# A change to a kernel

A Trainium2 kernel in Tile. Each change is traced through the code before it is run; then its result is given, and at the end why.

## The inputs

From the reference program:

~~~python
D_MODEL = 1024
BATCH = 1
SEQ = 256
DEPTH = 1
HEAD_DIM = 64
N_HEADS_FOX = 8
N_HEADS_MOBA = 8
FOX_WIDTH = N_HEADS_FOX * HEAD_DIM
MOBA_WIDTH = N_HEADS_MOBA * HEAD_DIM
MIX_WIDTH = FOX_WIDTH + MOBA_WIDTH
IN_WIDTH = 3 * FOX_WIDTH + 3 * MOBA_WIDTH + N_HEADS_FOX
Q_BLOCK = 128
MOBA_BLOCK = 256
MOBA_TOPK = 3
MOBA_Q_CHUNK = 64
NUM_BUCKETS = 32
MAX_DISTANCE = 128
N_EXPERTS = 32
TOP_K = 4
D_EXPERT = D_MODEL
SWIGLU_LIMIT = 7.0
SWIGLU_ALPHA = 1.702
EXPERT_ROW_BLOCK = 128
RMS_EPS = 1e-6
D_FF = 2816
F_GROUPS = 4
F_GROUP_CH = 128
F_WIDTH = F_GROUPS * F_GROUP_CH
DA_HEADS = 4
DA_HEAD_DIM = 64
DA_V_DIM = 2 * DA_HEAD_DIM
QK_WIDTH = DA_HEADS * 2 * DA_HEAD_DIM
V_WIDTH = DA_HEADS * DA_V_DIM
GATE_WIDTH = 2 * D_MODEL
IN_WIDTH_2 = F_WIDTH + 2 * QK_WIDTH + V_WIDTH + GATE_WIDTH
REL_BUCKETS = 32
REL_MAX_DIST = 128
NORM_EPS = 1e-6
SUBLN_EPS = 1e-5
_drawn_inputs = setup_inputs
def setup_inputs(seed=0):
    out = dict(first_inputs(seed))
    for name, value in second_inputs(seed + 1).items():
        if name != "x":
            out[name + "_2"] = value
    return out
def setup_inputs(seed=0):
    import zlib
    import numpy as np
    out = dict(_drawn_inputs(seed))
    spreads = {}
    factors = {'g_post_ffn': 3.39,
     'b_router': 2.841,
     'b_gate_up': 8.0,
     'b_down': 8.0,
     'ffn1_norm_2': 6.884,
     'mix_norm_2': 4.402,
     'lambda_q2_2': 37.52,
     'lambda_k2_2': 200.0,
     'subln_g_2': 179.325,
     'ffn2_norm_2': 29.562,
     'final_norm_2': 22.516,
     'rel_bias_2': 7.101,
     'lambda_k1_2': 4.118}
    for name, (base, spread) in spreads.items():
        noise = np.random.default_rng([zlib.crc32(name.encode()), seed]).standard_normal(out[name].shape)
        drawn = base * np.exp(spread * noise) if base else spread * noise
        out[name] = jnp.asarray(drawn.astype(out[name].dtype))
    for name, factor in factors.items():
        out[name] = (out[name] * factor).astype(out[name].dtype)
    return out
~~~

## The kernel

This version passes the check below. Parts that the changes do not touch are left out, as marked.

~~~python
import numpy as np
from contextlib import ExitStack
import concourse.bass as bass
import concourse.tile as tile
from concourse import mybir
import concourse._compat as _compat
def _quiet(msg, *args, **kwargs):
    pass
_compat.warn_once_per_call_stack = _quiet
_compat.log.warn_once_per_call_stack = _quiet
try:
    bass.log.warn_once_per_call_stack = _quiet
except Exception:
    pass
F32 = mybir.dt.float32
F32R = mybir.dt.float32r
BF = mybir.dt.bfloat16
I32 = mybir.dt.int32
U8 = mybir.dt.uint8
AF = mybir.ActivationFunctionType
OP = mybir.AluOpType
ET = mybir.EngineType
PSUM = bass.MemoryType.PSUM
AX = mybir.AxisListType
T, D, KD = 256, 1024, 8
NE, SL = 32, 64
FF, NFF = 2816, 22
RING = 6
NEG = -1.0e30
BIG = 1.0e6
_V = {}
# ... lines 32 to 38 left out
NVEC = _n
def _consts():
    p = np.arange(128)
    ident = np.eye(128)
    ones = np.ones((128, 128))
    iota = np.tile(np.arange(64), 2)[None, :] + np.zeros((128, 1))
# ... lines 45 to 74 left out
BID_THR = [1, 2, 3, 4, 5, 6, 7, 8, 12, 16, 23, 32, 46, 64, 91]
OVERFLOW_IFS = True
def build(tc, A, out, dbg=None):
# ... lines 78 to 81 left out
    keep = ctx.enter_context(tc.tile_pool(name="keep", bufs=1))
    rings = []
    def open_ring(n):
        cm = tc.tile_pool(name=f"ring{len(rings)}", bufs=n, reuse_waits="tile")
        rings.append({"cm": cm, "pool": cm.__enter__(), "cap": n, "live": []})
    def close_ring():
        rings.pop()["cm"].__exit__(None, None, None)
    open_ring(4)
    open_ring(RING - 4)
    dram = ctx.enter_context(tc.tile_pool(name="scratch", bufs=1, space=bass.MemoryType.DRAM))
    def dump(name, t):
        if name in dbg:
            nc.sync.dma_start(dbg[name], t)
    xT = keep.tile([128, KD, T], F32, name="xT")
    vecs = keep.tile([128, NVEC], F32, name="vecs")
    c1 = keep.tile([128, 416], F32, name="c1")
    nc.sync.dma_start(vecs, A["vecs"])
    nc.sync.dma_start(c1, A["c1"])
    ident, ones, iota, sel3 = c1[:, 0:128], c1[:, 128:256], c1[:, 256:384], c1[:, 384:416]
    def V(name, j=None):
        a, b = _V[name]
        return vecs[:, a:b] if j is None else vecs[:, a + j:a + j + 1]
    plan = []
    def add(key, src, cols=4096, parts=128):
        plan.append((key, src, cols, parts))
# ... lines 107 to 125 left out
    def plan_ffn(n):
        for c in range(11):
            add((n, "gu", c), A[n + "_gu"][c])
            if c % 2 == 0:
                k0 = 2 * c
                nk = min(4, NFF - k0)
                add((n, "dn", c // 2), A[n + "_wd"][128 * k0:128 * (k0 + nk), :].rearrange("(k p) f -> p k f", p=128),
                    1024 * nk)
# ... lines 134 to 144 left out
    tiles = {}
    state = {"issued": 0, "done": set()}
    first2 = index["ffn1", "gu", 0]
    def fill():
        while state["issued"] < len(plan):
# ... lines 150 to 163 left out
            t = rg["pool"].tile([128, 4096], F32, name="ring")
# ... lines 165 to 169 left out
            state["issued"] += 1
    def chunk(key):
        return tiles[index[key]]
    def release(key):
        i = index[key]
        tiles.pop(i)
        state["done"].add(i)
        fill()
    def split(pool, src, shape, tag, bufs, pattern=None):
        hi = pool.tile(shape, F32R, name=tag + "h", bufs=bufs)
        lo = pool.tile(shape, F32R, name=tag + "l", bufs=bufs)
        nc.scalar.activation(hi, src, AF.Copy)
        nc.vector.tensor_tensor(lo, src, hi.bitcast(F32), op=OP.subtract)
        return hi, lo
    class Stream:
        def __init__(self, pool, pieces, bufs):
            self.pool, self.pieces, self.bufs = pool, pieces, bufs
            self.made, self.used, self.t = 0, 0, {}
        def _make(self, n):
            while self.made < min(n, len(self.pieces)):
# ... lines 190 to 193 left out
                hi = self.pool.tile([128, 512], F32R, name="wh", bufs=self.bufs)
                lo = self.pool.tile([128, 512], F32R, name="wl", bufs=self.bufs)
# ... lines 196 to 206 left out
        def get(self):
            self._make(self.used + 1)
            self.used += 1
            return self.t.pop(self.used - 1)
        def ahead(self, n=None):
            self._make(self.used + (n or self.bufs - 1))
    def cols(key, kk=KD, tiles_=4):
        out_ = []
        for j in range(tiles_):
            for h in range(kk // 4):
                out_.append((key, lambda c, j=j, h=h: c.rearrange("p (k n) -> p k n", k=kk)[
                    :, 4 * h:4 * h + 4, 128 * j:128 * j + 128], j == tiles_ - 1 and h == kk // 4 - 1))
        return out_
    def krows(key, nk, n=512):
        m = n // 512
        return [(key, lambda c, i=i: c[:, 512 * i:512 * i + 512], i == nk * m - 1) for i in range(nk * m)]
    def mm3(o, wh, wl, mh, ml, start, stop):
        nc.tensor.matmul(o, lhsT=wh, rhs=mh, start=start, stop=False, skip_group_check=True)
        nc.tensor.matmul(o, lhsT=wh, rhs=ml, start=False, stop=False, skip_group_check=True)
        nc.tensor.matmul(o, lhsT=wl, rhs=mh, start=False, stop=stop, skip_group_check=True)
    def rstd_of(pool, ps_sum, n, eps, newton, tags=("rsv", "rsr")):
        v = pool.tile([128, T], F32, name=tags[0], bufs=1)
        nc.vector.tensor_scalar(v, ps_sum, 1.0 / n, eps, op0=OP.mult, op1=OP.add)
        r = pool.tile([128, T], F32, name=tags[1], bufs=1)
        nc.scalar.activation(r, v, AF.Ln)
        nc.scalar.activation(r, r, AF.Exp, scale=-0.5)
        if newton:
            a = pool.tile([128, T], F32, name="sq", bufs=3)
            nc.vector.scalar_tensor_tensor(a, r, -0.5, v, op0=OP.mult, op1=OP.mult)
            nc.vector.tensor_mul(a, a, r)
            nc.vector.scalar_tensor_tensor(r, a, 1.5, r, op0=OP.add, op1=OP.mult)
        return r
    LNEXP = "natural_log_exp_and_others"
    nc.scalar.preload_act_table_set(LNEXP)
    fa = ExitStack()
    pa = fa.enter_context(tc.tile_pool(name="pa", bufs=1, side="right"))
    ps = fa.enter_context(tc.tile_pool(name="psa", bufs=2, space=PSUM))
    c2 = pa.tile([128, 1036], F32, name="c2")
    mask, tri, strict = c2[:, 0:256], c2[:, 256:768], c2[:, 768:896]
    sel16, ab, flip = c2[:, 896:904], c2[:, 904:908], c2[:, 908:1036]
    oh = pa.tile([32, 384], F32, name="st", bufs=2)
    rb = pa.tile([32, 8], F32, name="rb")
    wr = keep.tile([128, KD, NE], F32, name="wr")
    wf = pa.tile([128, KD, 128], F32, name="vb")
    nc.gpsimd.memset(wf, 0.0)
    nc.sync.dma_start(xT, A["xT"])
    def small():
        for i in range(2):
            nc.sync.dma_start(wf[:, :, 8 * i:8 * i + 8], A["win_f"])
        nc.sync.dma_start(c2, A["c2"][:, 0:1036])
        nc.sync.dma_start(oh, A["c2"][0:32, 1036:1420])
        nc.sync.dma_start(rb, A["rel_bias"])
        nc.sync.dma_start(wr, A["w_router"].rearrange("(k p) e -> p k e", p=128))
    state["small"] = small
    fill()
    cs32 = pa.tile([128, KD, 32], F32, name="cs32")
    nc.vector.memset(cs32, 0.0)
    sg = pa.tile([128, KD], F32, name="sg")
# ... lines 265 to 268 left out
    def sumsq_tile(pool, pst, src, k, n=KD, eng="act"):
        sq = pool.tile([128, T], F32, name="sq", bufs=3)
        nc.scalar.activation(sq, src, AF.Square)
        nc.tensor.matmul(pst, lhsT=ones, rhs=sq, start=(k == 0), stop=(k == n - 1), skip_group_check=True)
    pss = ps.tile([128, T], F32, name="mm")
# ... lines 274 to 276 left out
    xr = pa.tile([128, KD, T], F32, name="qkb")
    for k in range(KD):
        nc.vector.tensor_mul(xr[:, k], xT[:, k], rs)
    mod = keep.tile([128, 48], F32, name="mod")
    ada_row = {}
    def ada(j):
        ada_a(j)
        ada_b(j)
    def ada_a(j):
        w = chunk(("ada", j))
        p = ps.tile([128, 512], F32, name="mm")
        for r in range(2):
            for g in range(4):
                k = 4 * r + g
                nc.tensor.matmul(p[32 * g:32 * g + 32], lhsT=cs32[:, k], rhs=w[:, 512 * k:512 * k + 512],
                                 start=(r == 0), stop=(r == 1), skip_group_check=True)
        release(("ada", j))
        ada_row[j] = pa.tile([128, 512], F32, name="row", bufs=1)
        nc.vector.tensor_copy(ada_row[j], p)
    def ada_b(j):
        row = ada_row.pop(j)
        pm = ps.tile([128, 4], F32, name="mm")
        for i in range(4):
            nc.tensor.matmul(pm[:, i:i + 1], lhsT=row[:, 128 * i:128 * i + 128], rhs=ones[:, 0:1],
                             start=True, stop=True)
        b0 = _V["b_ada"][0] + 4 * j
        nc.vector.tensor_add(mod[:, 4 * j:4 * j + 4], pm, vecs[:, b0:b0 + 4])
    for j in range(4):
        ada(j)
    def gain(name, sc0, g):
        a = keep.tile([128, KD], F32, name=name)
        nc.vector.scalar_tensor_tensor(a, mod[:, sc0:sc0 + 8], 1.0, V(g), op0=OP.add, op1=OP.mult)
        return a
    gm = gain("gm", 8, "g_pre_mix")
    biasM = keep.tile([128, 8, T], F32, name="bias8")
    def moba_table():
        pb = ps.tile([8, 384], F32, name="mm")
        nc.tensor.matmul(pb, lhsT=rb, rhs=oh, start=True, stop=True)
        tb = pa.tile([8, 384], F32, name="row", bufs=1)
        nc.vector.tensor_copy(tb, pb)
        tbd = dram.tile([8, 384], F32, name="tbd")
        nc.gpsimd.dma_start(tbd, tb)
        tap = tbd[:, :]
        nc.gpsimd.dma_start(biasM, bass.AP(tensor=tap.tensor, offset=tap.offset, ap=[[1, 128], [384, 8], [1, T]]))
    def moba_flip(i):
        p = ps.tile([128, 2, T], F32, name="mm")
        nc.tensor.matmul(p, lhsT=flip, rhs=biasM[:, 2 * i:2 * i + 2], start=True, stop=True)
        nc.vector.tensor_tensor(biasM[:, 2 * i:2 * i + 2], p, mask[:, None, :].to_broadcast([128, 2, T]), op=OP.add)
    qk, qT, kT, vt = {}, {}, {}, {}
    def proj_out(n):
        qk[n] = pa.tile([128, 2, 4, T], F32, name="qk" + n)
        qT[n], kT[n] = qk[n][:, 0], qk[n][:, 1]
        vt[n] = pa.tile([128, 2, 512], F32, name="v" + n)
# ... lines 330 to 339 left out
    ws = Stream(pa, pieces, 4)
    def proj_tile(st, p, bh, bl, kk=KD):
        for h in range(kk // 4):
            wh, wl = st.get()
            for i in range(4):
                k = 4 * h + i
                s = slice(128 * i, 128 * i + 128)
                mm3(p, wh[:, s], wl[:, s], bh[:, k], bl[:, k], k == 0, k == kk - 1)
            st.ahead()
    def proj_tok(st, pool, bh, bl):
        p = [pool.tile([128, 512], F32, name="mm") for _ in range(2)]
        for k in range(KD):
            wh, wl = st.get()
            for tt in range(2):
                s = slice(128 * tt, 128 * tt + 128)
                mm3(p[tt], bh[:, k, s], bl[:, k, s], wh, wl, k == 0, k == KD - 1)
            st.ahead()
        return p
    bg = keep.tile([96, 3072], BF, name="bg")
    def expert_bias():
        b = chunk(("bexp",))
        for i in range(12):
            s = slice(256 * i, 256 * i + 256)
            nc.gpsimd.tensor_copy(bg[0:96, s], b[0:96, s])
            r = pa.tile([96, 256], F32, name="cumS", bufs=2)
            for g in (32, 64):
                nc.gpsimd.tensor_tensor(r[g:g + 32], b[g:g + 32, s], bg[g:g + 32, s], op=OP.subtract)
                nc.gpsimd.tensor_copy(bg[g:g + 32, s], r[g:g + 32])
                if g == 64:
                    nc.gpsimd.tensor_tensor(r[g:g + 32], r[g:g + 32], bg[g:g + 32, s], op=OP.subtract)
                    nc.gpsimd.tensor_copy(bg[g:g + 32, s], r[g:g + 32])
    def q_tile(n, j):
        p = ps.tile([128, T], F32, name="mm")
        proj_tile(ws, p, hh, hl)
        nc.scalar.activation(qT[n][:, j], p, AF.Copy, scale=0.125)
    def k_tile(n, j):
        p = ps.tile([128, T], F32, name="mm")
        proj_tile(ws, p, hh, hl)
        nc.vector.tensor_copy(kT[n][:, j], p)
    hh = pa.tile([128, KD, T], F32R, name="big_h")
    hl = pa.tile([128, KD, T], F32R, name="big_l")
    for k in range(KD):
        nc.scalar.activation(hh[:, k], xr[:, k], AF.Identity, bias=mod[:, k:k + 1], scale=gm[:, k:k + 1])
        t = pa.tile([128, T], F32, name="sq", bufs=3)
# ... lines 384 to 393 left out
    pf = ps.tile([128, T], F32, name="mm")
    proj_tile(ws, pf, hh, hl)
    z = pa.tile([16, T], F32, name="z")
    az = pa.tile([16, T], F32, name="sq", bufs=3)
    lfT = pa.tile([128, 2, 16], F32, name="lfT")
    cum = {}
    cumB = pa.tile([16, T], F32, name="cumB")
    nc.vector.tensor_scalar(z, pf[0:16], V("b_forget")[0:16], None, op0=OP.add)
    nc.vector.scalar_tensor_tensor(az, z, -1.0, z, op0=OP.mult, op1=OP.max)
    nc.scalar.activation(az, az, AF.Exp, scale=-1.0)
    nc.vector.tensor_scalar(az, az, 1.0, None, op0=OP.add)
    nc.scalar.activation(az, az, AF.Ln)
    nc.vector.scalar_tensor_tensor(z, z, 0.0, az, op0=OP.min, op1=OP.subtract)
    def forget_sums():
        p = ps.tile([128, 2, 16], F32, name="sc", bufs=2)
        for tt in range(2):
            nc.tensor.transpose(p[:, tt], z[:, 128 * tt:128 * tt + 128], ident[0:16, 0:16])
        nc.vector.tensor_copy(lfT, p)
        pc = ps.tile([16, T], F32, name="sc", bufs=2)
        for tt in range(2):
            nc.tensor.matmul(pc, lhsT=lfT[:, tt], rhs=tri[:, T * tt:T * tt + T], start=(tt == 0), stop=(tt == 1))
        cum["A"] = pa.tile([16, T], F32, name="z")
        nc.vector.tensor_scalar(cum["A"], pc, ab[0:16, 0:1], ab[0:16, 1:2], op0=OP.mult, op1=OP.add)
        nc.vector.tensor_scalar(cumB, pc, ab[0:16, 2:3], ab[0:16, 3:4], op0=OP.mult, op1=OP.add)
    for tt, p in enumerate(proj_tok(ws, ps, hh, hl)):
# ... lines 419 to 421 left out
    PT = {}
    def head(h):
        return ("a", h) if h < 8 else ("b", h - 8)
    def scores(h):
        n, hd = head(h)
        r0, tl = 64 * (hd % 2), hd // 2
        q, k = qT[n], kT[n]
        p = ps.tile([128, 384], F32, name="sc", bufs=2)
        fox = n == "a"
        if fox:
            cs = pa.tile([16, T], F32, name="cumS", bufs=2)
            nc.gpsimd.tensor_scalar(cs, cum["A"], sel16[0:16, hd:hd + 1], None, op0=OP.mult)
        for c0, c1_ in ((0, 128), (128, 384)):
            qs, ks = slice(c0, c0 + 128), slice(0, c1_ - c0)
            nc.tensor.matmul(p[:, c0:c1_], lhsT=q[r0:r0 + 64, tl, qs], rhs=k[r0:r0 + 64, tl, ks],
                             start=True, stop=not fox, skip_group_check=True)
            if fox:
                nc.tensor.matmul(p[:, c0:c1_], lhsT=cs[:, qs], rhs=cumB[:, ks], start=False, stop=True,
                                 skip_group_check=True)
        s = pa.tile([128, 384], F32, name="s", bufs=2)
        nm = pa.tile([128, 2], F32, name="nm", bufs=2)
        sm = pa.tile([128, 2], F32, name="sm", bufs=4)
        b = mask if fox else biasM[:, hd]
        for i, (c0, c1_, b0) in enumerate(((0, 128, 128), (128, 384, 0))):
            nc.vector.tensor_tensor_reduce(out=s[:, c0:c1_], in0=p[:, c0:c1_], in1=b[:, b0:256], scale=-1.0,
                                           scalar=3.0e38, op0=OP.add, op1=OP.min, accum_out=nm[:, i:i + 1])
            nc.scalar.activation(s[:, c0:c1_], s[:, c0:c1_], AF.Exp, bias=nm[:, i:i + 1], scale=-1.0,
                                 accum_out=sm[:, i:i + 1])
        nc.vector.reciprocal(sm, sm)
        PT[h] = (s, sm)
    pmix, st_ = {}, {}
    def trans(h):
        s, _ = PT[h]
        pt = ps.tile([128, 384], F32, name="pt", bufs=1)
        for i in range(3):
            nc.tensor.transpose(pt[:, 128 * i:128 * i + 128], s[:, 128 * i:128 * i + 128], ident)
        st_[h] = pa.tile([128, 384], F32, name="st", bufs=2)
        if h % 2:
            nc.scalar.activation(st_[h], pt, AF.Copy)
        else:
            nc.vector.tensor_copy(st_[h], pt)
    def pv(h):
        n, hd = head(h)
        _, sm = PT.pop(h)
        st = st_.pop(h)
        if h % 2 == 0:
            pmix[h // 2] = (ps.tile([128, 2, 128], F32, name="mix", bufs=1),
                            pa.tile([128, 2, 128], F32, name="mix", bufs=4))
        pm_, mx = pmix[h // 2]
        o = slice(64 * (h % 2), 64 * (h % 2) + 64)
        v = vt[n][:, :, 64 * hd:64 * hd + 64]
        nc.tensor.matmul(pm_[:, 0, o], lhsT=st[:, 0:128], rhs=v[:, 0], start=True, stop=True, skip_group_check=True)
        nc.tensor.matmul(pm_[:, 1, o], lhsT=st[:, 128:256], rhs=v[:, 0], start=True, stop=False,
                         skip_group_check=True)
        nc.tensor.matmul(pm_[:, 1, o], lhsT=st[:, 256:384], rhs=v[:, 1], start=False, stop=True,
                         skip_group_check=True)
        for i in range(2):
            nc.vector.tensor_scalar(mx[:, i, o], pm_[:, i, o], sm[:, i:i + 1], None, op0=OP.mult)
    def mixT(j):
        _, mx = pmix.pop(j)
        pt = ps.tile([128, T], F32, name="vv", bufs=2)
        for i in range(2):
            nc.tensor.transpose(pt[:, 128 * i:128 * i + 128], mx[:, i], ident)
        nc.scalar.activation(mh[:, j], pt, AF.Copy)
        nc.vector.tensor_tensor(ml[:, j], pt, mh[:, j].bitcast(F32), op=OP.subtract)
    proj_out("b")
    mh = ml = None
    pvb = None
    for h in range(17):
        if h < 16:
            scores(h)
        if h == 8:
            mh = pa.tile([128, KD, T], F32R, name="big_h")
            ml = pa.tile([128, KD, T], F32R, name="big_l")
            expert_bias()
        if h < 8:
            (q_tile if h < 4 else k_tile)("b", h % 4)
            if h >= 1:
                trans(h - 1)
            if h == 0:
                pvb = [ps.tile([128, 512], F32, name="vv", bufs=2) for _ in range(2)]
            wh, wl = ws.get()
            for tt in range(2):
                t_ = slice(128 * tt, 128 * tt + 128)
                mm3(pvb[tt], hh[:, h, t_], hl[:, h, t_], wh, wl, h == 0, h == 7)
            ws.ahead()
# ... lines 508 to 510 left out
            if h in (2, 3, 4, 5):
                moba_flip(h - 2)
        else:
            if h > 8:
                ada_b(h - 5)
# ... lines 516 to 518 left out
            if h in (8, 9, 10, 11, 12, 13, 15):
                mixT(min(h - 8, 6))
            if h == 16:
                release(("bexp",))
# ... lines 523 to 527 left out
    gtm = keep.tile([128, KD], F32, name="gtm")
    nc.vector.tensor_mul(gtm, mod[:, 16:24], V("g_post_mix"))
    gf = gain("gf", 32, "g_pre_ffn")
    gtf = keep.tile([128, KD], F32, name="gtf")
    nc.vector.tensor_mul(gtf, mod[:, 40:48], V("g_post_ffn"))
    ys = pa.tile([128, KD, T], F32, name="qka")
    pss = ps.tile([128, T], F32, name="sc", bufs=2)
    late = []
    for nt in range(KD):
        p = ps.tile([128, T], F32, name="mm")
        proj_tile(ws, p, mh, ml)
        sq = pa.tile([128, T], F32, name="sq", bufs=3)
# ... lines 540 to 542 left out
        if nt:
            nc.tensor.matmul(pss, lhsT=ones, rhs=late.pop(0), start=(nt == 1), stop=False, skip_group_check=True)
    nc.tensor.matmul(pss, lhsT=ones, rhs=late.pop(0), start=False, stop=True, skip_group_check=True)
    rs = rstd_of(pa, pss, D, 1e-6, True)
    pss = ps.tile([128, T], F32, name="sc", bufs=2)
# ... lines 548 to 553 left out
    h2 = pa.tile([128, KD, T], F32, name="qkb")
    for k in range(KD):
        t = pa.tile([128, T], F32, name="sq", bufs=3)
        nc.vector.tensor_mul(t, xT[:, k], rs)
        nc.scalar.activation(h2[:, k], t, AF.Identity, bias=mod[:, 24 + k:25 + k], scale=gf[:, k:k + 1])
    posm = keep.tile([128, 2, NE], F32, name="posm")
    gate = keep.tile([128, 2, NE], F32, name="gate")
    cnt = keep.tile([1, NE], I32, name="cnt")
    pl = ps.tile([128, 2, NE], F32, name="mm")
    for tt in range(2):
        for k in range(KD):
            nc.tensor.matmul(pl[:, tt], lhsT=h2[:, k, 128 * tt:128 * tt + 128], rhs=wr[:, k], start=(k == 0),
                             stop=(k == KD - 1), skip_group_check=True)
    lg = pa.tile([128, 2, NE], F32, name="lg")
    nc.vector.tensor_tensor(lg, pl, V("b_router")[:, None, :].to_broadcast([128, 2, NE]), op=OP.add)
    m8 = pa.tile([128, 2, 8], F32, name="m8")
    lr = pa.tile([128, 2, NE], F32, name="lr")
    mk = pa.tile([128, 2, NE], F32, name="mk")
    nm2 = pa.tile([128, 2], F32, name="nm2")
    gs = pa.tile([128, 2], F32, name="gs")
    for tt in range(2):
        nc.vector.max(m8[:, tt], lg[:, tt])
        nc.vector.tensor_scalar(nm2[:, tt:tt + 1], m8[:, tt, 0:1], -1.0, None, op0=OP.mult)
        nc.vector.memset(m8[:, tt, 4:8], 3.0e38)
        nc.vector.match_replace(out=lr[:, tt], in_to_replace=m8[:, tt], in_values=lg[:, tt], imm_value=-3.0e38)
        nc.vector.tensor_tensor(mk[:, tt], lr[:, tt], lg[:, tt], op=OP.is_lt)
    pp = ps.tile([128, 2, NE], F32, name="mm")
    nc.tensor.matmul(pp[:, 0], lhsT=strict, rhs=mk[:, 0], start=True, stop=True, skip_group_check=True)
    nc.tensor.matmul(pp[:, 1], lhsT=ones, rhs=mk[:, 0], start=True, stop=False, skip_group_check=True)
    nc.tensor.matmul(pp[:, 1], lhsT=strict, rhs=mk[:, 1], start=False, stop=True, skip_group_check=True)
    pcnt = ps.tile([1, NE], F32, name="mm")
    for tt in range(2):
        nc.tensor.matmul(pcnt, lhsT=ones[:, 0:1], rhs=mk[:, tt], start=(tt == 0), stop=(tt == 1))
    nc.vector.tensor_copy(cnt, pcnt)
    nc.vector.tensor_scalar(posm, mk, -BIG, BIG, op0=OP.mult, op1=OP.add)
    nc.vector.tensor_tensor(posm, posm, pp, op=OP.add)
    for tt in range(2):
        nc.scalar.activation(gate[:, tt], lg[:, tt], AF.Exp, bias=nm2[:, tt:tt + 1])
        nc.vector.scalar_tensor_tensor(gate[:, tt], gate[:, tt], 1.0, mk[:, tt], op0=OP.mult, op1=OP.mult,
                                       accum_out=gs[:, tt:tt + 1])
    nc.vector.reciprocal(gs, gs)
    for tt in range(2):
        nc.vector.tensor_scalar(gate[:, tt], gate[:, tt], gs[:, tt:tt + 1], None, op0=OP.mult)
    dump("gate", gate); dump("posm", posm)
    h2t = keep.tile([128, 2, D], F32, name="bias8")
    for tt in range(2):
        for c in range(2):
            p = ps.tile([128, 512], F32, name="mm")
            for i in range(4):
                nc.tensor.transpose(p[:, 128 * i:128 * i + 128], h2[:, 4 * c + i, 128 * tt:128 * tt + 128], ident)
            if c:
                nc.scalar.activation(h2t[:, tt, 512 * c:512 * c + 512], p, AF.Copy)
            else:
                nc.vector.tensor_copy(h2t[:, tt, 512 * c:512 * c + 512], p)
    dump("h2t", h2t)
    fa.close()
    keep2 = ctx.enter_context(tc.tile_pool(name="keep2", bufs=1, side="right"))
    fm = ExitStack()
    open_ring(2)
    fill()
    pe = fm.enter_context(tc.tile_pool(name="pe", bufs=1, side="right"))
    ps = fm.enter_context(tc.tile_pool(name="pse", bufs=1, space=PSUM))
    acc = ps.tile([128, KD, T], F32, name="acc", bufs=1)
    sel = pe.tile([128, NE], BF, name="sel")
    nc.vector.tensor_copy(sel, sel3)
    started = [False] * 4
    nc.vector.memset(acc, 0.0)
    def slots(e, r):
        z, nb = ("z", 1) if r else ("", 2)
        po = pe.tile([128, 2], F32, name="po" + z, bufs=nb)
        nc.vector.tensor_scalar(po, posm[:, :, e], float(-SL * r), None, op0=OP.add)
        S = pe.tile([128, 2, SL], F32, name="S" + z, bufs=nb)
        Sg = pe.tile([128, 2, 128], F32, name="Sg" + z, bufs=nb)
        for tt in range(2):
            nc.vector.tensor_scalar(S[:, tt], iota[:, 0:SL], po[:, tt:tt + 1], None, op0=OP.is_equal)
            nc.vector.tensor_scalar(Sg[:, tt], iota, po[:, tt:tt + 1], gate[:, tt, e:e + 1], op0=OP.is_equal,
                                    op1=OP.mult)
        return S, Sg
    def gather(e, r, pre=None):
        S, Sg = pre or slots(e, r)
        p = ps.tile([128, KD, SL], F32, name="rot", bufs=2)
        for k in range(KD):
            for tt in range(2):
                nc.tensor.matmul(p[:, k], lhsT=h2t[:, tt, 128 * k:128 * k + 128], rhs=S[:, tt], start=(tt == 0),
                                 stop=(tt == 1), skip_group_check=True)
        xe = pe.tile([128, KD, SL], F32, name="xe" + ("z" if r else ""), bufs=1 if r else 2)
        nc.scalar.activation(xe, p, AF.Copy)
        return xe, Sg
    def sgT(Sg, r=0):
        p = ps.tile([128, T], F32, name="rot", bufs=2)
        for tt in range(2):
            nc.tensor.transpose(p[:, 128 * tt:128 * tt + 128], Sg[:, tt], ident)
        s = pe.tile([128, T], F32, name="SgT" + ("z" if r else ""), bufs=1 if r else 2)
        nc.scalar.activation(s, p, AF.Copy)
        return s
    def gate_up(e, xe, r=0):
        pg = ps.tile([128, 512], F32, name="h", bufs=2)
        pl_ = ps.tile([128, 512], F32, name="h", bufs=2)
        lse = sel[0:96, e:e + 1].to_broadcast([96, SL])
        for j in range(4):
            w = chunk(("gu", e, j)).rearrange("p (k f) -> p k f", k=2)
            for i, p in enumerate((pg, pl_)):
                if j == 0:
                    for hf in range(2):
                        c = 1024 * i + 512 * hf
                        nc.tensor.matmul(p[64 * hf:64 * hf + 64], lhsT=lse, rhs=bg[0:96, c:c + 512], start=True,
                                         stop=False, skip_group_check=True)
                for kk in range(2):
                    k = 2 * j + kk
                    for hf in range(2):
                        c = 1024 * i + 512 * hf
                        nc.tensor.matmul(p[64 * hf:64 * hf + 64], lhsT=xe[:, k], rhs=w[:, kk, c:c + 512],
                                         start=False, stop=(k == KD - 1), skip_group_check=True)
        g = pe.tile([128, 512], F32, name="glu", bufs=1)
        nc.vector.tensor_scalar(g, pg, 7.0, None, op0=OP.min)
        s = pe.tile([128, 512], F32, name="sig", bufs=1)
        nc.scalar.activation(s, g, AF.Sigmoid, scale=1.702)
        l = pe.tile([128, 512], F32, name="yz" if r else "lin", bufs=1)
        nc.vector.tensor_scalar(l, pl_, 7.0, -7.0, op0=OP.min, op1=OP.max)
        nc.vector.scalar_tensor_tensor(l, l, 1.0, g, op0=OP.add, op1=OP.mult)
        nc.vector.tensor_mul(l, l, s)
        return l
    def actT(a, t=None):
        p = ps.tile([128, 4, 128], F32, name="rot", bufs=2)
        for j in range(4):
            nc.tensor.transpose(p[:, j], a[:, 128 * j:128 * j + 128], ident)
        if t is None:
            t = pe.tile([128, 4, 128], F32, name="aT", bufs=1)
        nc.scalar.activation(t, p, AF.Copy)
        return t
    def down(e, at, r=0):
        py = ps.tile([128, 512], F32, name="h", bufs=2)
        lse = sel[0:96, e:e + 1].to_broadcast([96, SL])
        for oh_ in range(2):
            c = 2048 + 512 * oh_
            nc.tensor.matmul(py[64 * oh_:64 * oh_ + 64], lhsT=lse, rhs=bg[0:96, c:c + 512], start=True, stop=False,
                             skip_group_check=True)
        for c in range(2):
            w = chunk(("dn", e, c)).rearrange("p (k f) -> p k f", k=4)
            for j in range(4):
                for oh_ in range(2):
                    nc.tensor.matmul(py[64 * oh_:64 * oh_ + 64], lhsT=at[:, j, 64 * c:64 * c + 64],
                                     rhs=w[:, j, 512 * oh_:512 * oh_ + 512], start=False, stop=(c == 1 and j == 3),
                                     skip_group_check=True)
        y = pe.tile([128, 512], F32, name="y" + ("z" if r else ""), bufs=1 if r else 2)
        nc.scalar.activation(y, py, AF.Copy)
        return y
    def combine(y, s):
        for dd in range(4):
            for oh_ in range(2):
                nc.tensor.matmul(acc[:, 4 * oh_ + dd], lhsT=y[64 * oh_:64 * oh_ + 64, 128 * dd:128 * dd + 128],
                                 rhs=s[64 * oh_:64 * oh_ + 64, :], start=False, stop=False, skip_group_check=True)
    bias2 = keep2.tile([128, 4, 2, T], F32, name="bias2")
    pk = pe.tile([128, T], I32, name="bk1")
    pq = pe.tile([128, 2], I32, name="pq")
    nc.gpsimd.dma_start(pk, bass.AP(tensor=A["pos"].tensor, offset=A["pos"].offset, ap=[[0, 128], [1, T]]))
    nc.gpsimd.dma_start(pq, A["pos"].rearrange("(a p) -> p a", p=128))
    bucket = pe.tile([128, 2, T], BF, name="bucket")
    bscr = {}
    def buckets():
        def hl(t, shape, nm):
            parts = []
            for i, (op, by) in enumerate(((OP.arith_shift_right, 12), (OP.bitwise_and, 4095))):
                ti = pe.tile(shape, I32, name="sq", bufs=3)
                nc.vector.tensor_scalar(ti, t, by, None, op0=op)
                tf = pe.tile(shape, F32, name=nm + str(i))
                nc.vector.tensor_copy(tf, ti)
                parts.append(tf)
            hi, lo = parts
            return hi, lo
        kh, kl = hl(pk, [128, T], "pk")
        qh, ql = hl(pq, [128, 2], "pq")
        rel = pe.tile([128, 2, T], F32, name="glu", bufs=1)
        for a in range(2):
            r1 = pe.tile([128, T], F32, name="sq", bufs=3)
            nc.vector.tensor_scalar(r1, kh, qh[:, a:a + 1], 4096.0, op0=OP.subtract, op1=OP.mult)
            nc.vector.tensor_scalar(rel[:, a], kl, ql[:, a:a + 1], None, op0=OP.subtract)
            nc.vector.tensor_add(rel[:, a], rel[:, a], r1)
        n = pe.tile([128, 2, T], F32, name="nrel")
        nc.vector.scalar_tensor_tensor(n, rel, -1.0, rel, op0=OP.mult, op1=OP.max)
        nc.vector.tensor_scalar(bucket, rel, 0.0, 16.0, op0=OP.is_gt, op1=OP.mult)
        bscr["n"] = n
    def bucket_step(i):
        for th in BID_THR[3 * i:3 * i + 3]:
            nc.vector.scalar_tensor_tensor(bucket, bscr["n"], float(th), bucket, op0=OP.is_ge, op1=OP.add)
    def bias_step(b):
        m = pe.tile([128, 2, T], U8, name="bm", bufs=1)
        nc.vector.tensor_scalar(m, bucket, float(b), None, op0=OP.is_equal)
        for h in range(4):
            t0 = _V["rel_bias_2"][0] + 4 * b + h
            val = vecs[:, t0:t0 + 1]
            if b == 0:
                nc.vector.tensor_copy(bias2[:, h], val[:, :, None].to_broadcast([128, 2, T]))
            else:
                nc.vector.copy_predicated(bias2[:, h], m, val[:, :, None].to_broadcast([128, 2, T]))
    steps = [buckets] + [lambda i=i: bucket_step(i) for i in range(5)] + [lambda b=b: bias_step(b) for b in range(32)]
    nxt = gather(0, 0)
    pend = None
    for e in range(NE):
        xe, Sg = nxt
        pre = slots(e + 1, 0) if e + 1 < NE else None
        a = gate_up(e, xe)
        v = nc.values_load(cnt[0:1, e:e + 1], engines=[ET.PE, ET.Activation, ET.DVE], min_val=0, max_val=T,
                           skip_runtime_bounds_check_because="a count of at most 256 tokens")
        more = [pe.tile([128, 4, 128], F32, name=f"aTz{r}") for r in range(1, 4)]
        with ExitStack() as st:
            for r in range(1, 4):
                st.enter_context(tc.If(v > SL * r))
                xe2, _ = gather(e, r)
                actT(gate_up(e, xe2, r), more[r - 1])
        for j in range(4):
            release(("gu", e, j))
        if e + 1 < NE:
            nxt = gather(e + 1, 0, pre)
        s = sgT(Sg)
        at = actT(a)
        if pend:
            combine(*pend)
        y = down(e, at)
        pend = (y, s)
        with ExitStack() as st:
            for r in range(1, 4):
                st.enter_context(tc.If(v > SL * r))
                s2 = sgT(slots(e, r)[1], r)
                combine(down(e, more[r - 1], r), s2)
        for j in range(2):
            release(("dn", e, j))
        for _ in range(2):
            if steps:
                steps.pop(0)()
    combine(*pend)
    pss = ps.tile([128, T], F32, name="rot", bufs=2)
    nc.scalar.preload_act_table_set(LNEXP)
    for k in range(KD):
        sumsq_tile(pe, pss, acc[:, k], k)
    rs = rstd_of(pe, pss, D, 1e-6, False, ("sig", "lin"))
    for k in range(KD):
        t = pe.tile([128, T], F32, name="sq", bufs=3)
# ... lines 792 to 799 left out
    pb2 = fb.enter_context(tc.tile_pool(name="pb2", bufs=1, side="right"))
    def ffn_pieces(n):
        out_ = []
        dn_ = []
        for t in range(NFF):
            for i in range(2):
                for h in range(2):
                    out_.append(((n, "gu", t // 2), lambda c, t=t, i=i, h=h: c.rearrange("p (k n) -> p k n", k=KD)[
                        :, 4 * h:4 * h + 4, 256 * i + 128 * (t % 2):256 * i + 128 * (t % 2) + 128],
                        t % 2 == 1 and i == 1 and h == 1))
            dn_.append([((n, "dn", t // 4), lambda c, t=t, h=h: c[:, 1024 * (t % 4) + 512 * h:
                                                                 1024 * (t % 4) + 512 * h + 512],
                         h == 1 and (t % 4 == 3 or t == NFF - 1)) for h in range(2)])
            if t >= 2:
                out_ += dn_[t - 2]
        return out_ + dn_[NFF - 2] + dn_[NFF - 1]
    pieces = ffn_pieces("ffn1") + cols(("win2", 1)) + cols(("win2", 2)) + krows(("win2", 3), KD) \
        + krows(("win2", 0), KD)
# ... lines 818 to 825 left out
    def norm_begin(ps_, g, need_ps):
        xh = pb2.tile([128, KD, T], F32R, name="big_h")
        xl = pb2.tile([128, KD, T], F32R, name="big_l")
        pss_ = ps_.tile([128, T], F32, name=need_ps, bufs=2)
        for k in range(KD):
            gk = V(g, k)
            nc.scalar.activation(xh[:, k], xT[:, k], AF.Copy, scale=gk)
            nc.vector.scalar_tensor_tensor(xl[:, k], xT[:, k], gk, xh[:, k].bitcast(F32), op0=OP.mult,
                                           op1=OP.subtract)
        for k in range(KD):
            sq = pb2.tile([128, T], F32, name="sq", bufs=3)
            nc.scalar.activation(sq, xT[:, k], AF.Square)
            nc.tensor.matmul(pss_, lhsT=ones, rhs=sq, start=(k == 0), stop=(k == KD - 1), skip_group_check=True)
        r = rstd_of(pb2, pss_, D, 1e-6, False)
        return xh, xl, r
    def ffn(n, g):
        fx = ExitStack()
        ps_ = fx.enter_context(tc.tile_pool(name="ps" + n, bufs=1, space=PSUM))
        pd = ps_.tile([128, KD, T], F32, name="pd", bufs=1)
        pf_ = fx.enter_context(tc.tile_pool(name="pf" + n, bufs=1, side="right"))
        nc.scalar.preload_act_table_set(LNEXP)
        xh, xl, r = norm_begin(ps_, g, "gu")
        act = {}
        def gu(t):
            p = ps_.tile([128, 2, T], F32, name="gu", bufs=2)
            for i in range(2):
                proj_tile(ws, p[:, i], xh, xl)
            a = pf_.tile([128, 2, T], F32, name="a", bufs=2)
            nc.vector.tensor_tensor(a, p, r[:, None, :].to_broadcast([128, 2, T]), op=OP.mult)
            s = pf_.tile([128, T], F32, name="sl", bufs=2)
            nc.scalar.activation(s, a[:, 0], AF.Silu)
            nc.vector.tensor_mul(a[:, 0], s, a[:, 1])
            act[t] = split(pf_, a[:, 0], [128, T], "act", 3)
        def dn(t):
            ah, al = act.pop(t)
            for h in range(2):
                wh, wl = ws.get()
                for i in range(4):
                    j = 4 * h + i
                    c = slice(128 * i, 128 * i + 128)
                    mm3(pd[:, j], wh[:, c], wl[:, c], ah, al, t == 0 and j % 2 == 0, t == NFF - 1)
                ws.ahead()
        for t in range(NFF):
            gu(t)
            if t >= 2:
                dn(t - 2)
        dn(NFF - 2)
        dn(NFF - 1)
        for k in range(KD):
            nc.vector.scalar_tensor_tensor(xT[:, k], pd[:, k], 0.5, xT[:, k], op0=OP.mult, op1=OP.add)
        fx.close()
    def mixer():
        fx = ExitStack()
        ps_ = fx.enter_context(tc.tile_pool(name="psm", bufs=2, space=PSUM))
        pmx = fx.enter_context(tc.tile_pool(name="pmx", bufs=1, side="right"))
        nc.scalar.preload_act_table_set(LNEXP)
        xh, xl, r = norm_begin(ps_, "mix_norm_2", "mm")
        prt = ps_.tile([128, 2, 128], F32, name="mm")
        for tt in range(2):
            nc.tensor.transpose(prt[:, tt], r[:, 128 * tt:128 * tt + 128], ident)
        rt = pmx.tile([128, 2], F32, name="rt")
        nc.vector.tensor_copy(rt, prt[:, :, 0])
        lm = pmx.tile([128, 2], F32, name="lm")
        lscr = pmx.tile([128, 64], F32, name="lscr")
# ... lines 890 to 895 left out
        nlam = pmx.tile([128, 1], F32, name="nlam")
        nc.vector.tensor_scalar(nlam, lm[:, 0:1], lm[:, 1:2], 0.2, op0=OP.subtract, op1=OP.add)
        nc.vector.tensor_scalar(nlam, nlam, -1.0, None, op0=OP.mult)
        sub = pmx.tile([128, 1], F32, name="sub")
        nc.vector.tensor_scalar(sub, V("subln_g_2"), 1.0 - (0.8 - 0.6), None, op0=OP.mult)
        q2 = pmx.tile([128, 4, T], F32, name="q2")
        k2 = pmx.tile([128, 4, T], F32, name="k2")
        v2 = pmx.tile([128, 2, 512], F32, name="v2")
        u2 = pmx.tile([128, 2, 512], F32, name="u2")
        sig = pmx.tile([128, KD, 2, T], F32, name="sig")
        dft = pmx.tile([128, 1280], F32, name="dft")
        nc.gpsimd.dma_start(dft, A["dft"])
        def pt(evac):
            p = ps_.tile([128, T], F32, name="mm")
            proj_tile(ws, p, xh, xl)
            evac(p)
        def ptok(dst):
            for tt, p in enumerate(proj_tok(ws, ps_, xh, xl)):
                nc.scalar.activation(dst[:, tt], p, AF.Copy, scale=rt[:, tt:tt + 1])
        for j in range(4):
            pt(lambda p: nc.vector.scalar_tensor_tensor(q2[:, j], p, 0.125, r, op0=OP.mult, op1=OP.mult))
# ... lines 917 to 920 left out
        def sc2(h, qt):
            pr = []
            sm = pmx.tile([128, 2], F32, name="sm2", bufs=3)
            nm = pmx.tile([128, 2], F32, name="nm2", bufs=3)
            pps = [ps_.tile([128, T], F32, name="sc", bufs=2) for _ in range(2)]
# ... lines 926 to 928 left out
            for m in range(2):
                s = pmx.tile([128, T], F32, name="s2", bufs=3)
                nc.vector.tensor_tensor_reduce(out=s, in0=pps[m], in1=bias2[:, h, qt], scale=-1.0, scalar=3.0e38,
                                               op0=OP.add, op1=OP.min, accum_out=nm[:, m:m + 1])
                nc.scalar.activation(s, s, AF.Exp, bias=nm[:, m:m + 1], scale=-1.0, accum_out=sm[:, m:m + 1])
                pr.append(s)
            nc.vector.reciprocal(sm, sm)
# ... lines 936 to 939 left out
        oh = pmx.tile([128, 4, T], F32R, name="oh")
        ol = pmx.tile([128, 4, T], F32R, name="ol")
        def pv2(h):
            p = ps_.tile([128, 2, T], F32, name="at", bufs=1)
            for qt in range(2):
                a = att.pop((h, qt))
                for kt in range(2):
                    nc.tensor.transpose(p[:, kt, 128 * qt:128 * qt + 128], a[:, 128 * kt:128 * kt + 128], ident)
            at = pmx.tile([128, 2, T], F32, name="atT", bufs=2)
            nc.scalar.activation(at, p, AF.Copy)
            po = ps_.tile([128, 2, T], F32, name="ot", bufs=1)
            for kt in range(2):
                nc.tensor.matmul(po[:, 0], lhsT=v2[:, kt, 128 * h:128 * h + 128], rhs=at[:, kt], start=(kt == 0),
                                 stop=(kt == 1), skip_group_check=True)
            sq = pb2.tile([128, T], F32, name="sq", bufs=3)
            nc.scalar.activation(sq, po[:, 0], AF.Square)
            o = pmx.tile([128, T], F32, name="o", bufs=1)
            nc.vector.tensor_scalar(o, po[:, 0], sub, None, op0=OP.mult)
            nc.tensor.matmul(po[:, 1], lhsT=ones, rhs=sq, start=True, stop=True, skip_group_check=True)
            ro = rstd_of(pmx, po[:, 1], 128, 1e-5, False)
            nc.vector.tensor_mul(o, o, ro)
            nc.scalar.activation(oh[:, h], o, AF.Copy)
            nc.vector.tensor_tensor(ol[:, h], o, oh[:, h].bitcast(F32), op=OP.subtract)
        yh = pmx.tile([128, 4, T], F32R, name="yh")
        yl = pmx.tile([128, 4, T], F32R, name="yl")
        def fourier(g):
            c = dft
            p = ps_.tile([128, 2, T], F32, name="at", bufs=1)
            for i in range(2):
                for tt in range(2):
                    nc.tensor.matmul(p[:, i], lhsT=u2[:, tt, 128 * g:128 * g + 128],
                                     rhs=c[:, 512 * i + T * tt:512 * i + T * tt + T], start=(tt == 0),
                                     stop=(tt == 1), skip_group_check=True)
            v = pmx.tile([128, 2, T], F32, name="atT", bufs=2)
            nc.vector.tensor_copy(v, p)
            po = ps_.tile([128, 2, T], F32, name="ot", bufs=1)
            for i in range(2):
                nc.tensor.matmul(po[:, 0], lhsT=c[:, 1024 + 128 * i:1152 + 128 * i], rhs=v[:, i], start=(i == 0),
                                 stop=(i == 1), skip_group_check=True)
            nc.scalar.activation(yh[:, g], po[:, 0], AF.Copy)
            nc.vector.tensor_tensor(yl[:, g], po[:, 0], yh[:, g].bitcast(F32), op=OP.subtract)
        sc2(0, 0)
        ptok(u2)
# ... lines 983 to 990 left out
        for j in range(16):
            if order:
                order.pop(0)()
            side, nt = j // 8, j % 8
            pt(lambda p: nc.vector.tensor_mul(sig[:, nt, side], p, r))
        while order:
            order.pop(0)()
        for k in range(KD):
            nc.scalar.activation(sig[:, k], sig[:, k], AF.Sigmoid)
        dump("oh", oh.bitcast(F32)); dump("yh", yh.bitcast(F32))
        gh = pb2.tile([128, KD, T], F32R, name="big_h")
        gl = pb2.tile([128, KD, T], F32R, name="big_l")
        for nt in range(KD):
            p = ps_.tile([128, 2, T], F32, name="mm")
            proj_tile(ws, p[:, 0], yh, yl, 4)
            proj_tile(ws, p[:, 1], oh, ol, 4)
            m = pmx.tile([128, 2, T], F32, name="mg", bufs=1)
            nc.vector.tensor_tensor(m, p, sig[:, nt], op=OP.mult)
            nc.vector.tensor_add(m[:, 0], m[:, 0], m[:, 1])
            nc.scalar.activation(gh[:, nt], m[:, 0], AF.Copy)
            nc.vector.tensor_tensor(gl[:, nt], m[:, 0], gh[:, nt].bitcast(F32), op=OP.subtract)
        for nt in range(KD):
            p = ps_.tile([128, T], F32, name="mm")
# ... lines 1014 to 1021 left out
    psl = fb.enter_context(tc.tile_pool(name="psl", bufs=1, space=PSUM))
    pss = psl.tile([128, T], F32, name="mm")
# ... lines 1024 to 1033 left out
def _colchunks(w, n=512):
    K, N = w.shape
    return np.ascontiguousarray(w.reshape(K // 128, 128, N // n, n).transpose(2, 1, 0, 3)).reshape(
        N // n, 128, K // 128 * n)
def _perpart(v):
    return np.ascontiguousarray(v.reshape(-1, 128).T)
def _rows(v):
    return np.broadcast_to(v.reshape(1, -1), (128, v.size))
# ... lines 1042 to 1078 left out
def kernel(**inputs):
# ... lines 1080 to 1083 left out
    args = {n[3:]: nc.dram_tensor(n, v.shape, mybir.dt.from_np(v.dtype), kind="ExternalInput").ap()
            for n, v in arrays.items()}
    out = nc.dram_tensor("out_0", (KD, 128, T), F32, kind="ExternalOutput").ap()
# ... lines 1087 to 1092 left out
~~~

## The check

Each version is built for the chip and then run in the instruction-level simulator with its race detector on. The run must end, and the outputs must be finite and agree with the reference within bounds. A version can fail by a data race, a semaphore race, a deadlock, NaN or inf, wrong values, a read of memory that it has not written, or a refusal by the build. The simulator fills memory that was never written with NaN and refuses most reads of bytes that still belong to an earlier tile. Tile gives a tile its slot at its first write; tiles of one tag take their slots in the order in which the code first writes them, while other ready work may be reordered; a deadlock over slots is found when the kernel is built.

## Change 1, to the kernel above

~~~diff
--- before.py
+++ after.py
@@ -621,7 +621,7 @@
     def slots(e, r):
         z, nb = ("z", 1) if r else ("", 2)
         po = pe.tile([128, 2], F32, name="po" + z, bufs=nb)
-        nc.vector.tensor_scalar(po, posm[:, :, e], float(-SL * r), None, op0=OP.add)
+        nc.vector.tensor_scalar(po, posm[:, :, e], float(-(32 + SL * r) if r else 0), None, op0=OP.add)
         S = pe.tile([128, 2, SL], F32, name="S" + z, bufs=nb)
         Sg = pe.tile([128, 2, 128], F32, name="Sg" + z, bufs=nb)
         for tt in range(2):
@@ -703,6 +703,69 @@
             for oh_ in range(2):
                 nc.tensor.matmul(acc[:, 4 * oh_ + dd], lhsT=y[64 * oh_:64 * oh_ + 64, 128 * dd:128 * dd + 128],
                                  rhs=s[64 * oh_:64 * oh_ + 64, :], start=False, stop=False, skip_group_check=True)
+    def gate_up_q(e, at, sgt):
+        po = pe.tile([128, 2], F32, name="poz", bufs=1)
+        nc.vector.tensor_scalar(po, posm[:, :, e], -64.0, None, op0=OP.add)
+        S = pe.tile([128, 2, SL], F32, name="Sz", bufs=1)[:, :, 0:32]
+        Sg = pe.tile([128, 2, 128], F32, name="Sgz", bufs=1)
+        it = iota[:, 0:32]
+        for tt in range(2):
+            nc.vector.tensor_scalar(S[:, tt], it, po[:, tt:tt + 1], None, op0=OP.is_equal)
+        for tt in range(2):
+            nc.vector.tensor_scalar(Sg[:, tt].rearrange("p (g s) -> p g s", g=4), it[:, None, :].to_broadcast([128, 4, 32]), po[:, tt:tt + 1],
+                                    gate[:, tt, e:e + 1], op0=OP.is_equal, op1=OP.mult)
+        p = ps.tile([128, KD, 32], F32, name="rot", bufs=2)
+        for k in range(KD):
+            for tt in range(2):
+                nc.tensor.matmul(p[:, k], lhsT=h2t[:, tt, 128 * k:128 * k + 128], rhs=S[:, tt], start=(tt == 0),
+                                 stop=(tt == 1), skip_group_check=True)
+        xe = pe.tile([128, KD, SL], F32, name="xez", bufs=1)[:, :, 0:32]
+        nc.scalar.activation(xe, p, AF.Copy)
+        p = ps.tile([128, T], F32, name="rot", bufs=2)
+        for tt in range(2):
+            nc.tensor.transpose(p[:, 128 * tt:128 * tt + 128], Sg[:, tt], ident)
+        nc.scalar.activation(sgt, p, AF.Copy)
+        p = ps.tile([128, 512], F32, name="h", bufs=2)
+        lse = sel[0:96, e:e + 1].to_broadcast([96, 32])
+        for k in range(-1, KD):
+            w = chunk(("gu", e, max(k, 0) // 2)).rearrange("p (k f) -> p k f", k=2)
+            for g in range(4):
+                c = slice(512 * g, 512 * g + 512)
+                if k < 0:
+                    nc.tensor.matmul(p[32 * g:32 * g + 32], lhsT=lse, rhs=bg[0:96, c], start=True, stop=False,
+                                     skip_group_check=True)
+                else:
+                    nc.tensor.matmul(p[32 * g:32 * g + 32], lhsT=xe[:, k], rhs=w[:, k % 2, c], start=False,
+                                     stop=(k == KD - 1), skip_group_check=True)
+        g = pe.tile([128, 512], F32, name="glu", bufs=1)[0:64]
+        nc.vector.tensor_scalar(g, p[0:64], 7.0, None, op0=OP.min)
+        s = pe.tile([128, 512], F32, name="sig", bufs=1)[0:64]
+        nc.scalar.activation(s, g, AF.Sigmoid, scale=1.702)
+        l = pe.tile([128, 512], F32, name="yz", bufs=1)[0:64]
+        nc.vector.tensor_scalar(l, p[64:128], 7.0, -7.0, op0=OP.min, op1=OP.max)
+        nc.vector.scalar_tensor_tensor(l, l, 1.0, g, op0=OP.add, op1=OP.mult)
+        nc.vector.tensor_mul(l, l, s)
+        p = ps.tile([128, 4, 64], F32, name="rot", bufs=2)
+        for j in range(4):
+            nc.tensor.transpose(p[:, j], l[:, 128 * j:128 * j + 128], ident[0:64, 0:64])
+        nc.scalar.activation(at, p, AF.Copy)
+    def down_q(e, at):
+        p = ps.tile([128, 512], F32, name="h", bufs=2)
+        lse = sel[0:96, e:e + 1].to_broadcast([96, 32])
+        for o in range(2):
+            nc.tensor.matmul(p[64 * o:64 * o + 32], lhsT=lse, rhs=bg[0:96, 2048 + 512 * o:2560 + 512 * o], start=True,
+                             stop=False, skip_group_check=True)
+        for j in range(4):
+            for o in range(2):
+                for c in range(2):
+                    w = chunk(("dn", e, c)).rearrange("p (k f) -> p k f", k=4)
+                    g = 64 * o + 32 * c
+                    nc.tensor.matmul(p[g:g + 32], lhsT=at[:, j, 32 * c:32 * c + 32],
+                                     rhs=w[:, j, 512 * o:512 * o + 512], start=(c == 1 and j == 0), stop=(j == 3),
+                                     skip_group_check=True)
+        y = pe.tile([128, 512], F32, name="yz", bufs=1)
+        nc.scalar.activation(y, p, AF.Copy)
+        return y
     bias2 = keep2.tile([128, 4, 2, T], F32, name="bias2")
     pk = pe.tile([128, T], I32, name="bk1")
     pq = pe.tile([128, 2], I32, name="pq")
@@ -716,7 +779,10 @@
             for i, (op, by) in enumerate(((OP.arith_shift_right, 12), (OP.bitwise_and, 4095))):
                 ti = pe.tile(shape, I32, name="sq", bufs=3)
                 nc.vector.tensor_scalar(ti, t, by, None, op0=op)
-                tf = pe.tile(shape, F32, name=nm + str(i))
+                if nm == "pk":
+                    tf = pe.tile([128, 512], F32, name=("sig", "lin")[i], bufs=1)[:, 0:T]
+                else:
+                    tf = pe.tile(shape, F32, name=nm + str(i))
                 nc.vector.tensor_copy(tf, ti)
                 parts.append(tf)
             hi, lo = parts
@@ -756,9 +822,13 @@
         v = nc.values_load(cnt[0:1, e:e + 1], engines=[ET.PE, ET.Activation, ET.DVE], min_val=0, max_val=T,
                            skip_runtime_bounds_check_because="a count of at most 256 tokens")
         more = [pe.tile([128, 4, 128], F32, name=f"aTz{r}") for r in range(1, 4)]
+        aq = pe.tile([128, 4, 64], F32, name="aTq")
+        sq_ = pe.tile([128, T], F32, name="SgTz", bufs=1)
         with ExitStack() as st:
+            st.enter_context(tc.If(v > SL))
+            gate_up_q(e, aq, sq_)
             for r in range(1, 4):
-                st.enter_context(tc.If(v > SL * r))
+                st.enter_context(tc.If(v > 32 + SL * r))
                 xe2, _ = gather(e, r)
                 actT(gate_up(e, xe2, r), more[r - 1])
         for j in range(4):
@@ -772,8 +842,10 @@
         y = down(e, at)
         pend = (y, s)
         with ExitStack() as st:
+            st.enter_context(tc.If(v > SL))
+            combine(down_q(e, aq), sq_)
             for r in range(1, 4):
-                st.enter_context(tc.If(v > SL * r))
+                st.enter_context(tc.If(v > 32 + SL * r))
                 s2 = sgT(slots(e, r)[1], r)
                 combine(down(e, more[r - 1], r), s2)
         for j in range(2):
~~~

### Trace

1. Hunks, in the diff's order.
 - `slots`: the offset for r ≥ 1 becomes 32 + 64r, and 0 for r = 0. It writes `po`/`poz`.
 - `gate_up_q`: a new 32-slot pass. Pool tags are `poz`, `Sz`, `Sgz`, `xez`, `glu`, `sig` and `yz`; PSUM tags are `rot` (three times) and `h` (once). It writes `sgt` and `at`.
 - `down_q`: PSUM tag `h`, pool tag `yz`. It reads the `dn` chunks, `bg`, `sel` and `at`.
 - `buckets`: the two `pk` halves move from their own tags to `sig` and `lin`, as `[128, 512]` cut to 0:T.
 - Main loop: new tiles `aq` (tag `aTq`) and `sq_` (tag `SgTz`). An outer `If(v > SL)` runs the new pass, and the inner tests become `v > 32 + SL * r`.

2. Do the slot ranges still cover every token exactly once? Pass 0 matches ranks 0..63. The new pass adds -64.0 and compares with `iota[:, 0:32]`, which is 0..31, so it takes ranks 64..95. Pass r = 1 subtracts 96 and takes 96..159, r = 2 takes 160..223, and r = 3 takes 224..287. The guards are v > 64, 96, 160 and 224. A count of 256 ends at rank 255, inside the last pass. Unselected tokens hold about 1e6 from `posm` and match nothing. The ranges abut without overlap.

3. `Sg` in the new pass: `Sg[:, tt].rearrange("p (g s) -> p g s", g=4)` is [128, 4, 32], with the same 32 columns written four times. All 128 columns are written before the transposes. After `transpose`, `sgt[32g + s, t]` holds the gate of slot s for each g in 0..3. The scalars `po` and `gate` are both F32 [128, 1], so the Trainium skill's rule in "VectorE: DVE Perf Modes" that two pointer scalars share a dtype is met.

4. Gather: `p[:, k]` is [128, 32], and eight of them make 1 KiB in one bank. Each k runs tt = 0 with start, then tt = 1. The start of k = 1 clears only bits, and group k = 0 is already finished, so no sum is lost. `xe` is the view `[:, :, 0:32]`, and only that view is read. `S` is likewise written and read in 0:32 only, so no unwritten column is touched.

5. Gate and up matmuls. At k = -1 the chunk index is `max(k, 0) // 2` = 0, and for g = 0..3 the bias row set `bg[0:96, 512g:512g+512]` goes to p[32g:32g+32] with start=True. At k = 0, `w[:, 0, 512g:...]` accumulates; at k = 5 the chunk is 2 and the half 1; at k = 7 the chunk is 3, half 1, with stop. Could the four open groups clear each other? The Trainium skill's page "PSUM — Partial Sum Buffer" gives the zero region as bank × written quadrants, and 32 output columns touch exactly one quadrant, so each start clears only its own. Output at partition 96 matches `ada_a`, which places `p[32 * g:32 * g + 32]` from a [128, 32] stationary operand.

6. Layout against the older pass: there columns 1024·i + 512·hf give i = 0 gate and i = 1 linear. Here g = 0, 1 are gate halves in p[0:64] and g = 2, 3 linear halves in p[64:128]. The lines `p[0:64]` into `g` and `p[64:128]` into `l` agree. Is reading partitions 64..127 and writing 0..63 legal on VectorE? The only tensor input is in PSUM, 64 partitions on each side. The skill's hold rule for VectorE judges an input's start quadrant and an output's start quadrant separately, so each operand carries its own start. The later two-input lines have `l`, `g` and `s` all at partition 0, so the hazard of inputs in different quadrants does not arise.

7. The transposes: `l[:, 128j:...]` is [64, 128] with `ident[0:64, 0:64]`, giving [128, 64] per j. Row 32c + s of `l` holds features 512c..512c+511, so `at[:, j, 32c + s]` is feature 512c + 128j + f. `dn` chunk c, block j covers rows 512c + 128j. They match.

8. `down_q` starts are the suspicious part: bias is written only to quadrants 0 and 2, and `start=(c == 1 and j == 0)`. Are quadrants 1 and 3 begun? With j = 0, o = 0, c = 0: g = 0, start False, after the bias start in the same quadrant. With c = 1: g = 32, start True, in a fresh quadrant. With o = 1: g = 64 accumulates on bias and g = 96 starts. At j = 1 and 2 all accumulate, and j = 3 stops all four. Every row of p is written. The bias appears once per output half.

9. Does `combine` sum the two c partials? It contracts y[64·oh : 64·oh+64], which holds c = 0 in its first 32 rows and c = 1 in the next 32, with s rows that repeat the same slots. The contraction adds both partials with the same gate. Values come out right.

10. Lifetime of `sq_` and `aq`. Both are first written inside the first `If(v > SL)` and read in the second under the same condition, so no path reads them unwritten. `SgTz` has one buffer: the write order is sq_(e), then `sgT(slots(e, r)[1], r)` for r = 1..3, then sq_(e + 1). Does s2 wait on something behind itself? The reader of sq_, `combine(down_q(e, aq), sq_)`, precedes the inner loop, so the slot frees first. Between the two blocks nothing else uses `SgTz`; the main path's `sgT(Sg)` uses `SgT`.

11. Other single-buffer tags: `yz` holds `l` until the transposes, then inner `gate_up` tiles in turn; later down_q's `y` until its combine, then inner `y` tiles. `poz`, `Sz`, `Sgz`, `xez`, `glu` and `sig` are each consumed before the next code-order write. For `rot`, three tiles pass through two slots; the first is drained by the `xe` copy before the third is needed. `h` takes one tile after `pg` and `pl_`, whose readers are already traced. No cycle appears.

12. Chunks: the `gu` releases follow the first If, and the `dn` releases follow the second, so `chunk(...)` is live in both new functions.

13. `buckets` runs at the end of trip e = 0. `kh` in `sig` and `kl` in `lin` follow that trip's uses and are last read by the `r1` and `rel[:, a]` lines, before trip 1 writes either tag. `rel` takes `glu`, a different tag. Only 0:T is written and read.

14. Space: `aTq` adds 4·64·4 = 1024 bytes per partition; dropping `pk0` and `pk1` frees 2·1024 bytes. The net is 1024 bytes less, and PSUM tags keep their sizes.

15. Weighing: no fault was followed to an end. The riskiest new access is the read of PSUM quadrants 1 and 3 in `down_q`, closed by `start=(c == 1 and j == 0)`; next is the partition shift in `p[64:128]`, supported by the separately judged starts. The new Ifs use only PE, Activation and DVE, the engines that load `v`. The forecast is that this version passes.

Verdict before the run: it passes the check (chance of passing: 88 in 100).

### Result

The version deadlocked.

~~~text
DeadlockException: Deadlock detected!
Tile SgTz_2777 (needed by I-2765, BassTileConditionalBlock from kernel.py::844) is waiting for a slot of tag 'SgTz' (without tag= or offset=, a tile's tag is its name) of pool 'pe' (bufs=1); all of that tag's slots are held by SgTz_2351.
If the tiles on a line above must be live at the same time, raise bufs= for their tag or give some of them another tag.
  line 1159, in kernel: with tile.TileContext(nc) as tc:
~~~

## Trying a fix

The message says that `SgTz_2777`, needed by the conditional block of line 844, finds the only `SgTz` slot held by `SgTz_2351`. By the diff's numbering, line 844 opens the second `with ExitStack()`. `sq_` is created outside both blocks, written by `gate_up_q` in the first and read by `combine(down_q(e, aq), sq_)` in the second, so its slot is freed only behind the second block. That block is scheduled as one unit and also holds `s2 = sgT(slots(e, r)[1], r)`, which needs an `SgTz` slot: the block waits on itself. The new `sq_` line with `name="SgTz"` set it off. The repair tried here lets `sq_` and `s2` live together. A tag for `sq_` alone suffices; `aq` and `more` already have their own.

~~~diff
--- before.py
+++ after.py
@@ -824,5 +824,5 @@
         more = [pe.tile([128, 4, 128], F32, name=f"aTz{r}") for r in range(1, 4)]
         aq = pe.tile([128, 4, 64], F32, name="aTq")
-        sq_ = pe.tile([128, T], F32, name="SgTz", bufs=1)
+        sq_ = pe.tile([128, T], F32, name="SgTq", bufs=1)
         with ExitStack() as st:
             st.enter_context(tc.If(v > SL))
~~~

`SgTz` then serves only `s2`, created and consumed inside the second block as before the change. `SgTq` passes from one trip's second block to the next trip's first, the same pattern as `aTq`. The tag costs 1024 bytes per partition; with 1024 for `aTq` this equals the 2048 freed by `pk0` and `pk1`, so `pe` returns to its former total. The remaining risk is a hidden fault in the new pass, such as its quadrant writes, which looks small. Chance of passing: 87 in 100.

The patched version passed the check.

The run confirms that a separate tag for `sq_` removes the deadlock and that the new pass meets the check; the patched version was not run on a chip. The patch cures the fault for the check. It gives up 1024 bytes per partition, the whole saving of step 14. No other printed place needs the same repair.

## Why change 1 failed

The deciding rule is Tile's: an `If` block is scheduled as one discrete unit, and a tile's release depends on all its accessors. A tile first written before a block and read inside it therefore keeps its slot until that whole block is placed. In the starting kernel each `SgTz` tile was created, written and last read within the second block, so none was carried into it from outside.

On a chip. The build stops while the instructions are being ordered, so no program exists and nothing reaches a chip.

The trace in hindsight. Step 10 went wrong: "The reader of sq_, `combine(down_q(e, aq), sq_)`, precedes the inner loop, so the slot frees first." It treated the block as straight-line code, in which a slot could be released part-way. The printed code let this be seen: `sq_` is written under one `tc.If` and read under another, and `s2` asks for the same tag, `bufs=1`, inside that second block.

Step 11's "No cycle appears" left this tag to step 10, and step 15 ranked a PSUM read as the riskiest access.

Step 6 used the VectorE hold rule to support the shift in `p[64:128]`. That rule says when an instruction starts, not which operands are legal. The patched version keeps that line.

The coverage of ranks in step 2, the starts in step 8 and the 1024-byte net in step 14 recount correctly.

To carry over. When a Tile `If` block reads a tile first written before that block, whether in an earlier block or outside any block, check whether the block, nested blocks included, first writes another tile of the same tag. The carried tile's slot counts as held until the whole block is placed, so `bufs` must leave a slot for the tiles written inside; with `bufs=1` there is none.
